# A change to a kernel

A Trainium2 kernel in Tile. Each change is traced through the code before it is run; then its result is given, and at the end why.

## The inputs

From the reference program:

~~~python
D_MODEL = 2048
BATCH = 1
SEQ = 256
DEPTH = 1
HEAD_DIM = 128
MIX_WIDTH = D_MODEL
MOBA_WIDTH = MIX_WIDTH // 2
MOBA_HEADS = MOBA_WIDTH // HEAD_DIM
MOBA_BLOCK = 256
MOBA_TOPK = 3
MOBA_QCHUNK = 32
DIFF_WIDTH = MIX_WIDTH - MOBA_WIDTH
DIFF_V_DIM = 2 * HEAD_DIM
DIFF_HEADS = DIFF_WIDTH // DIFF_V_DIM
DIFF_QK_DIM = HEAD_DIM
DIFF_QK_WIDTH = DIFF_HEADS * 2 * DIFF_QK_DIM
DIFF_QBLOCK = 128
IN_SIZES = (MOBA_WIDTH, MOBA_WIDTH, MOBA_WIDTH, DIFF_QK_WIDTH, DIFF_QK_WIDTH, DIFF_WIDTH)
IN_WIDTH = sum(IN_SIZES)
N_GROUPS = 4
EXPERTS_PER_GROUP = 8
N_EXPERTS = N_GROUPS * EXPERTS_PER_GROUP
EXPERT_TOPK = 2
D_EXPERT = D_MODEL // 4
RMS_EPS = 1e-6
ALIBI_MAX_BIAS = 8.0
kernel_name = "hymba_moba_diffattn_hmoe"
_drawn_inputs = setup_inputs
def setup_inputs(seed: int = 0) -> dict:
    key = jax.random.key(seed)
    ks = jax.random.split(key, 20)
    f32 = jnp.float32
    nrm = lambda k, shape, s: jax.random.normal(k, shape, f32) * s
    L = DEPTH
    return {
        "x": jax.random.normal(ks[0], (BATCH, SEQ, D_MODEL), f32),
        "norm_mix_w": 1.0 + nrm(ks[1], (L, D_MODEL), 0.02),
        "w_in": nrm(ks[2], (L, D_MODEL, IN_WIDTH), D_MODEL ** -0.5),
        "lambda_q1": nrm(ks[3], (L, DIFF_QK_DIM), 0.1),
        "lambda_k1": nrm(ks[4], (L, DIFF_QK_DIM), 0.1),
        "lambda_q2": nrm(ks[5], (L, DIFF_QK_DIM), 0.1),
        "lambda_k2": nrm(ks[6], (L, DIFF_QK_DIM), 0.1),
        "diff_subln_w": 1.0 + nrm(ks[7], (L, DIFF_V_DIM), 0.02),
        "w_out": nrm(ks[8], (L, MIX_WIDTH, D_MODEL), MIX_WIDTH ** -0.5),
        "norm_ffn_w": 1.0 + nrm(ks[9], (L, D_MODEL), 0.02),
        "w_router_group": nrm(ks[10], (L, D_MODEL, N_GROUPS), D_MODEL ** -0.5),
        "b_router_group": nrm(ks[11], (L, N_GROUPS), 0.01),
        "w_router_expert": nrm(ks[12], (L, D_MODEL, N_EXPERTS), D_MODEL ** -0.5),
        "b_router_expert": nrm(ks[13], (L, N_EXPERTS), 0.01),
        "w_gate": nrm(ks[14], (L, N_EXPERTS, D_MODEL, D_EXPERT), D_MODEL ** -0.5),
        "w_up": nrm(ks[15], (L, N_EXPERTS, D_MODEL, D_EXPERT), D_MODEL ** -0.5),
        "w_down": nrm(ks[16], (L, N_EXPERTS, D_EXPERT, D_MODEL), D_EXPERT ** -0.5),
        "norm_final_w": 1.0 + nrm(ks[17], (D_MODEL,), 0.02),
    }
def setup_inputs(seed=0):
    import zlib
    import numpy as np
    out = dict(_drawn_inputs(seed))
    spreads = {}
    factors = {'b_router_group': 8.0,
     'b_router_expert': 11.331,
     'norm_final_w': 22.642,
     'diff_subln_w': 3.133,
     'norm_ffn_w': 3.766}
    for name, (base, spread) in spreads.items():
        noise = np.random.default_rng([zlib.crc32(name.encode()), seed]).standard_normal(out[name].shape)
        drawn = base * np.exp(spread * noise) if base else spread * noise
        out[name] = __import__('jax').numpy.asarray(drawn.astype(out[name].dtype))
    for name, factor in factors.items():
        out[name] = (out[name] * factor).astype(out[name].dtype)
    return out
~~~

## The kernel

This version passes the check below. Parts that the changes do not touch are left out, as marked.

~~~python
from contextlib import ExitStack
import concourse.bass as bass
import concourse.tile as tile
from concourse import mybir
from concourse.bass import ds
from concourse.masks import make_identity
from concourse._compat import with_exitstack
F32 = mybir.dt.float32
F32R = mybir.dt.float32r
BF16 = mybir.dt.bfloat16
I32 = mybir.dt.int32
AF = mybir.ActivationFunctionType
ALU = mybir.AluOpType
AX = mybir.AxisListType
PSUM = bass.MemoryType.PSUM
P = 128
T = 256
NTT = T // P
D = 2048
NK = D // P
W_IN = 6144
CH = 512
NDC = D // CH
EPS = 1e-6
LAMBDA_INIT = 0.8 - 0.6
QSCALE = P ** -0.5
MASK = -1e30
NE = 32
NGRP = 4
EPG = 8
F = 512
NF = F // P
C = 32
EB = 4
NITEM = 16
N_RING = 12
QA, KA, VA, QB, KB, VB = (i * 1024 for i in range(6))
def row_broadcast(src, offset, n):
    return bass.AP(tensor=src.tensor, offset=src.offset + offset, ap=[[0, P], [1, n]])
@with_exitstack
def hybrid_trunk_kernel(ctx: ExitStack, tc: tile.TileContext, x, norm_mix_w, w_in, lambda_q1, lambda_k1,
                        lambda_q2, lambda_k2, diff_subln_w, w_out, norm_ffn_w, w_router_group,
                        b_router_group, w_router_expert, b_router_expert, w_gate, w_up, w_down,
                        norm_final_w, out):
    nc = tc.nc
    x, out, w_in, w_out = x[0], out[0], w_in[0], w_out[0]
    w_gate, w_up, w_down = w_gate[0], w_up[0], w_down[0]
    const = ctx.enter_context(tc.tile_pool(name="const", bufs=1))
    big = ctx.enter_context(tc.tile_pool(name="big", bufs=1))
    work = ctx.enter_context(tc.tile_pool(name="work", bufs=2))
    psum = ctx.enter_context(tc.tile_pool(name="psum", bufs=4, space=PSUM))
    uid = [0]
    def nm(s):
        uid[0] += 1
        return f"{s}_{uid[0]}"
    def ps(tag, shape):
        return psum.tile(shape, F32, tag=tag, name=nm("ps" + tag), bufs=4)
    def wt(tag, shape, dtype=F32, bufs=2):
        return work.tile(shape, dtype, tag=tag, name=nm(tag), bufs=bufs)
    def ring(shape, dtype=F32):
        return big.tile(shape, dtype, tag="ring", name=nm("ring"), bufs=N_RING)
    def ct(shape, name, dtype=F32):
        return const.tile(shape, dtype, name=name)
    def rsqrt(dst, v, tag):
        n = list(dst.shape)
        t = wt(tag, n, bufs=1)
        nc.vector.tensor_scalar(dst.bitcast(I32), v.bitcast(I32), -0.5, 1597463007.0, op0=ALU.mult, op1=ALU.add)
        for _ in range(3):
            nc.vector.tensor_mul(t, dst, dst)
            nc.vector.tensor_mul(t, t, v)
            nc.vector.tensor_scalar(t, t, -0.5, 1.5, op0=ALU.mult, op1=ALU.add)
            nc.vector.tensor_mul(dst, dst, t)
    xa = const.tile([P, NTT, D], F32, name="xa")
    x_v = x.rearrange("(a p) d -> p a d", p=P)
    def load_x(c):
        nc.sync.dma_start(xa[:, :, c * CH:(c + 1) * CH], x_v[:, :, c * CH:(c + 1) * CH])
    load_x(0)
    rows = wt("junk", [34, P], bufs=1)
    nc.scalar.dma_start(rows[0:16, :], norm_mix_w[0].rearrange("(k p) -> k p", p=P))
    nc.scalar.dma_start(rows[16:18, :], diff_subln_w[0].rearrange("(k p) -> k p", p=P))
    nc.scalar.dma_start(rows[18:34, :], norm_ffn_w[0].rearrange("(k p) -> k p", p=P))
    ident = ct([P, P], "ident")
    make_identity(nc, ident)
    cols = ct([P, 34], "cols")
    pc = ps("B", [P, 34])
    nc.tensor.transpose(pc, rows, ident[0:34, 0:34])
    nc.vector.tensor_copy(cols, pc)
    nmix, nsub, nffn = cols[:, 0:16], cols[:, 16:18], cols[:, 18:34]
    xh = [ring([P, 8, T], F32R) for _ in range(2)]
    xl = [ring([P, 8, T], F32R) for _ in range(2)]
    ssx = ct([P, NTT, NDC], "ssx")
    def x_chunk(c):
        for kp in range(2 * c, 2 * c + 2):
            pt = ps("B", [P, 2, T])
            for k in range(2):
                kt = 2 * kp + k
                for t in range(NTT):
                    nc.tensor.transpose(pt[:, k, t * P:(t + 1) * P], xa[:, t, kt * P:(kt + 1) * P], ident)
            for k in range(2):
                kt = 2 * kp + k
                h, l = xh[kt // 8][:, kt % 8, :], xl[kt // 8][:, kt % 8, :]
                nc.scalar.activation(h, pt[:, k, :], AF.Copy, scale=nmix[:, kt:kt + 1])
                nc.vector.scalar_tensor_tensor(l, pt[:, k, :], nmix[:, kt:kt + 1], h.bitcast(F32),
                                               op0=ALU.mult, op1=ALU.subtract)
    def x_stats(c):
        for t in range(NTT):
            junk = wt("junk", [P, CH], bufs=1)
            nc.scalar.activation(junk, xa[:, t, c * CH:(c + 1) * CH], AF.Square,
                                 accum_out=ssx[:, t, c:c + 1])
    def load_w(src, k0, c0, nk=4, parts=1):
        piece = ring([P, nk, CH])
        n = nk // parts
        for i in range(parts):
            nc.sync.dma_start(piece[:, i * n:(i + 1) * n, :],
                              src[(k0 + i * n) * P:(k0 + (i + 1) * n) * P, c0:c0 + CH]
                              .rearrange("(k p) c -> p k c", p=P))
        return piece
    def product(pts, lh, ll, piece, first, last):
        for kp in range(2):
            whl = wt("w8", [P, 2, 2, CH], F32R)
            wh, wl = whl[:, 0], whl[:, 1]
            w = piece[:, 2 * kp:2 * kp + 2, :]
            nc.scalar.activation(wh, w, AF.Copy)
            nc.vector.tensor_tensor(wl, w, wh.bitcast(F32), op=ALU.subtract)
            for k in range(2):
                kt = 2 * kp + k
                st, sp = first and kt == 0, last and kt == 3
                for t in range(NTT):
                    nc.tensor.matmul(pts[t], lh(kt, t), wh[:, k, :], start=st, stop=False)
                    nc.tensor.matmul(pts[t], lh(kt, t), wl[:, k, :], start=False, stop=False)
                    nc.tensor.matmul(pts[t], ll(kt, t), wh[:, k, :], start=False, stop=sp)
    def x_lhs(tiles, q):
        return lambda kt, t: tiles[(4 * q + kt) // 8][:, (4 * q + kt) % 8, t * P:(t + 1) * P]
    rstd = ct([P, NTT], "rstd")
    rstdq = ct([P, NTT], "rstdq")
    def make_rstd():
        v = wt("var", [P, NTT], bufs=1)
        nc.vector.tensor_reduce(v, ssx, axis=AX.X, op=ALU.add)
        nc.vector.tensor_scalar(v, v, 1.0 / D, EPS, op0=ALU.mult, op1=ALU.add)
        rsqrt(rstd, v, "rsq_a")
        nc.vector.tensor_scalar(rstdq, rstd, QSCALE, None, op0=ALU.mult)
    def project(col0, dst, scale, first=False):
        pts = [ps("A", [P, CH]) for _ in range(NTT)]
        for q in range(4):
            if first and q > 0:
                load_x(q)
            piece = load_w(w_in, 4 * q, col0, parts=2 if first and q == 0 else 1)
            if first:
                x_chunk(q)
            product(pts, x_lhs(xh, q), x_lhs(xl, q), piece, q == 0, q == 3)
        if first:
            for q in range(4):
                x_stats(q)
            make_rstd()
        for t in range(NTT):
            nc.scalar.activation(dst[:, t, :], pts[t], AF.Copy, scale=scale[:, t:t + 1])
    dist = ct([P, 3 * P], "dist")
    lam = ct([P, 1], "lam")
    def attention_consts():
        nc.gpsimd.iota(dist[:, 0:P], pattern=[[1, P]], base=0, channel_multiplier=-1,
                       allow_small_or_imprecise_dtypes=True)
        nc.gpsimd.iota(dist[:, P:3 * P], pattern=[[1, T]], base=-P, channel_multiplier=-1,
                       allow_small_or_imprecise_dtypes=True)
        nc.gpsimd.affine_select(dist[:, 0:P], dist[:, 0:P], pattern=[[-1, P]], compare_op=ALU.is_ge,
                                fill=MASK, base=0, channel_multiplier=1)
        nc.gpsimd.affine_select(dist[:, P:3 * P], dist[:, P:3 * P], pattern=[[-1, T]], compare_op=ALU.is_ge,
                                fill=MASK, base=P, channel_multiplier=1)
        lv = wt("junk", [P, 4, P], bufs=1)
        for i, v in enumerate((lambda_q1, lambda_q2, lambda_k1, lambda_k2)):
            nc.scalar.dma_start(lv[:, i, :], row_broadcast(v, 0, P))
        nc.vector.tensor_mul(lv[:, 0:2, :], lv[:, 0:2, :], lv[:, 2:4, :])
        ls = wt("lams", [P, 2], bufs=1)
        nc.vector.tensor_reduce(ls, lv[:, 0:2, :], axis=AX.X, op=ALU.add)
        nc.scalar.activation(ls, ls, AF.Exp)
        nc.vector.tensor_sub(lam, ls[:, 0:1], ls[:, 1:2])
        nc.vector.tensor_scalar(lam, lam, LAMBDA_INIT, None, op0=ALU.add)
    QT = (slice(0, P), slice(P, 3 * P))
    def bias_of(slope):
        b = wt("bias", [P, 3 * P])
        nc.gpsimd.tensor_scalar(b, dist, slope, None, op0=ALU.mult)
        return b
    def softmax(qk, c0, bias):
        pt = ps("B", [P, 2, T])
        for i in range(2):
# ... lines 185 to 188 left out
        sc = ps("B", [P, 3 * P])
# ... lines 190 to 192 left out
        mx = wt("smax", [P, NTT], bufs=4)
# ... lines 194 to 203 left out
    def transposed(pr):
        pt = ps("B", [P, 3, P])
        for i in range(3):
            nc.tensor.transpose(pt[:, i, :], pr[:, i * P:(i + 1) * P], ident)
        aT = wt("aT", [P, 3, P])
        nc.scalar.activation(aT, pt, AF.Copy)
        return aT
    def moba_head(qk, v, j, slope, mx, ft):
        pr, rs = softmax(qk, j * P, bias_of(slope))
        for t in range(NTT):
            nc.vector.tensor_scalar(pr[:, QT[t]], pr[:, QT[t]], rs[:, t:t + 1], None, op0=ALU.mult)
        aT = transposed(pr)
        po = ps("B", [P, T])
        nc.tensor.matmul(po, v[:, 0, j * P:(j + 1) * P], aT[:, 0:2, :].rearrange("p a t -> p (a t)"),
                         start=True, stop=False)
        nc.tensor.matmul(po[:, P:T], v[:, 1, j * P:(j + 1) * P], aT[:, 2, :], start=False, stop=True)
        nc.scalar.activation(mx[:, 0, ft, :], po, AF.Copy)
        nc.vector.tensor_tensor(mx[:, 1, ft, :], po, mx[:, 0, ft, :].bitcast(F32), op=ALU.subtract)
    def diff_head(qk, v, j, slope, mx, ft):
        bias = bias_of(slope)
        p1, r1 = softmax(qk, 2 * j * P, bias)
# ... lines 225 to 232 left out
        po = ps("B", [P, NTT, 2 * P])
# ... lines 234 to 247 left out
        pt = ps("B", [P, 2, T])
# ... lines 249 to 256 left out
    def projections(cq, ck, cv, first=False):
        qk = big.tile([P, 2, NTT, CH], F32, tag="qk", name=nm("qk"), bufs=2)
        v = big.tile([P, NTT, CH], F32, tag="v", name=nm("v"), bufs=2)
        project(cq, qk[:, 0], rstdq, first)
        project(ck, qk[:, 1], rstd)
        project(cv, v, rstd)
        return qk, v
    def attention(kind, half, qk, v):
        mx = big.tile([P, 2, 4, T], F32R, tag="mx", name=nm("mx"), bufs=3)
        if kind == "diff":
            for j in range(2):
                diff_head(qk, v, j, 2.0 ** (-2 * (2 * half + j + 1)), mx, 2 * j)
        else:
            for j in range(4):
                moba_head(qk, v, j, 2.0 ** (-(4 * half + j + 1)), mx, j)
        return mx
    def out_product(mx, ft0, done=None):
        for dc in range(NDC):
            pts = [ps("A", [P, CH]) for _ in range(NTT)]
            piece = load_w(w_out, ft0, dc * CH)
            product(pts, lambda kt, t: mx[:, 0, kt, t * P:(t + 1) * P],
                    lambda kt, t: mx[:, 1, kt, t * P:(t + 1) * P], piece, True, True)
            for t in range(NTT):
                xs = xa[:, t, dc * CH:(dc + 1) * CH]
                nc.vector.tensor_add(xs, xs, pts[t])
            if done is not None:
                done(dc)
    wrs = ct([P, NK, 36], "wrs")
    bias36 = ct([P, 36], "bias36")
    nfp = ct([P, NK], "nfp")
    iota1 = ct([P, P], "iota1")
    desc8 = ct([P, NE], "desc8")
    desc4 = ct([P, NGRP], "desc4")
    sel36 = ct([P, 36], "sel36")
    before = ct([P, P], "before", BF16)
    ones = ct([P, P], "ones", BF16)
    upto = ct([NE, NE], "upto")
    def router_consts():
        nc.gpsimd.dma_start(wrs[:, :, 0:4], w_router_group[0].rearrange("(k p) g -> p k g", p=P))
        nc.gpsimd.dma_start(wrs[:, :, 4:36], w_router_expert[0].rearrange("(k p) g -> p k g", p=P))
        nc.vector.tensor_tensor(wrs, wrs, nffn[:, :, None].to_broadcast([P, NK, 36]), op=ALU.mult)
        nc.gpsimd.dma_start(bias36[:, 0:4], row_broadcast(b_router_group, 0, 4))
        nc.gpsimd.dma_start(bias36[:, 4:36], row_broadcast(b_router_expert, 0, NE))
        nc.gpsimd.dma_start(nfp, norm_ffn_w[0].rearrange("(p k) -> p k", k=NK))
        kw = dict(allow_small_or_imprecise_dtypes=True)
        nc.gpsimd.iota(iota1, pattern=[[1, P]], base=1, channel_multiplier=0, **kw)
        nc.gpsimd.iota(desc8, pattern=[[0, NGRP], [-1, EPG]], base=EPG, channel_multiplier=0, **kw)
        nc.gpsimd.iota(desc4, pattern=[[-1, NGRP]], base=NGRP, channel_multiplier=0, **kw)
        nc.vector.tensor_add(sel36, ident[:, 0:36], ident[:, 64:100])
        nc.vector.memset(ones, 1.0)
        nc.gpsimd.affine_select(before, ones, pattern=[[1, P]], compare_op=ALU.is_gt, fill=0.0,
                                base=0, channel_multiplier=-1)
        ones_f = wt("ones_f", [NE, NE], bufs=1)
        nc.vector.memset(ones_f, 1.0)
        nc.gpsimd.affine_select(upto, ones_f, pattern=[[1, NE]], compare_op=ALU.is_ge, fill=0.0,
                                base=0, channel_multiplier=-1)
    ss2 = ct([P, NTT, NDC], "ss2")
    pl = [None]
    def router_chunk(dc):
        if dc == 0:
            pl[0] = ps("B", [P, T])
        for kp in range(2 * dc, 2 * dc + 2):
            pt = ps("B", [P, 2, T])
# ... lines 320 to 333 left out
    rstd2 = ct([P, NTT], "rstd2")
    hp = []
    comb = ct([P, NTT, NGRP, EPG], "comb")
    mask = ct([P, NTT, NGRP, EPG], "mask", BF16)
    posm = ct([P, NTT, NE], "posm")
    def bc(ap, shape):
        while len(ap.shape) < len(shape):
            ap = ap[..., None]
        return ap.to_broadcast(shape)
    def route():
        v = wt("var", [P, NTT], bufs=1)
        nc.vector.tensor_reduce(v, ss2, axis=AX.X, op=ALU.add)
        nc.vector.tensor_scalar(v, v, 1.0 / D, EPS, op0=ALU.mult, op1=ALU.add)
        rsqrt(rstd2, v, "rsq_a")
        lgT = wt("qkT", [P, T])
        nc.vector.memset(lgT, 0.0)
        for k in range(2):
            nc.vector.tensor_copy(lgT[64 * k:64 * k + 36, :], pl[0][64 * k:64 * k + 36, :])
        for t in range(NTT):
            h = big.tile([P, NK, P], F32, tag="mx", name=nm("hp"), bufs=3)
            nc.scalar.activation(h, xa[:, t, :].rearrange("t (p k) -> t k p", k=NK), AF.Copy,
                                 scale=rstd2[:, t:t + 1])
            hp.append(h)
        pg = ps("B", [P, NTT, 36])
        for t in range(NTT):
            nc.tensor.matmul(pg[:, t, :], lgT[:, t * P:(t + 1) * P], sel36, start=True, stop=True)
        lg = wt("lg", [P, NTT, 36], bufs=1)
        for t in range(NTT):
            nc.vector.scalar_tensor_tensor(lg[:, t, :], pg[:, t, :], rstd2[:, t:t + 1], bias36,
                                           op0=ALU.mult, op1=ALU.add)
        S4, S8 = [P, NTT, NGRP], [P, NTT, NGRP, EPG]
        def r4(name):
            return wt("r_" + name, S4, bufs=1)
        def r8(name):
            return wt("r_" + name, S8, bufs=1)
        d8 = desc8[:, None, :].to_broadcast([P, NTT, NE])
        def flat(ap):
            return ap.rearrange("p a g e -> p a (g e)")
        ex = wt("r_ex", [P, NTT, 2, NGRP], bufs=1)
        el = lg[:, :, 4:36].rearrange("p a (g e) -> p a g e", e=EPG)
        m1 = r4("m1")
        nc.vector.tensor_reduce(m1, el, axis=AX.X, op=ALU.max)
        es = r8("es")
        nc.vector.tensor_tensor(es, el, bc(m1, S8), op=ALU.subtract)
        oh1 = r8("oh1")
        nc.vector.scalar_tensor_tensor(flat(oh1), flat(es), 0.0, d8, op0=ALU.is_equal, op1=ALU.mult)
        q1 = r4("q1")
        nc.vector.tensor_reduce(q1, oh1, axis=AX.X, op=ALU.max)
        nc.vector.tensor_tensor(oh1, oh1, bc(q1, S8), op=ALU.is_equal)
        nc.vector.scalar_tensor_tensor(flat(es), flat(oh1), MASK, flat(es), op0=ALU.mult, op1=ALU.add)
        m2 = ex[:, :, 1, :]
        nc.vector.tensor_reduce(m2, es, axis=AX.X, op=ALU.max)
# ... lines 386 to 389 left out
        oh2 = r8("oh2")
        nc.vector.tensor_tensor(oh2, es, bc(m2, S8), op=ALU.is_equal)
        nc.vector.tensor_tensor(flat(oh2), flat(oh2), d8, op=ALU.mult)
        nc.vector.tensor_reduce(q1, oh2, axis=AX.X, op=ALU.max)
        nc.vector.tensor_tensor(oh2, oh2, bc(q1, S8), op=ALU.is_equal)
        ohg = r4("ohg")
        nc.vector.scalar_tensor_tensor(ohg, gs, 0.0, desc4[:, None, :].to_broadcast(S4),
                                       op0=ALU.is_equal, op1=ALU.mult)
        nc.vector.tensor_reduce(gm, ohg, axis=AX.X, op=ALU.max)
        nc.vector.tensor_tensor(ohg, ohg, bc(gm, S4), op=ALU.is_equal)
        both = r8("both")
        nc.vector.tensor_add(both, oh1, oh2)
        nc.vector.tensor_tensor(mask, both, bc(ohg, S8), op=ALU.mult)
        pp = ps("B", [P, NTT, NE])
        m_of = [mask[:, t].rearrange("p g e -> p (g e)") for t in range(NTT)]
        nc.tensor.matmul(pp[:, 0, :], before, m_of[0], start=True, stop=True)
        nc.tensor.matmul(pp[:, 1, :], ones, m_of[0], start=True, stop=False)
        nc.tensor.matmul(pp[:, 1, :], before, m_of[1], start=False, stop=True)
        nc.vector.scalar_tensor_tensor(posm, pp, 1.0, mask.rearrange("p a g e -> p a (g e)"),
                                       op0=ALU.add, op1=ALU.mult)
        nc.scalar.activation(ex, ex, AF.Exp)
        gsum = wt("r_gsum", [P, NTT], bufs=1)
        nc.vector.tensor_reduce(gsum, ex[:, :, 0, :], axis=AX.X, op=ALU.add)
        w1, w2 = r4("w1"), r4("w2")
        nc.vector.tensor_scalar(w1, ex[:, :, 1, :], 1.0, None, op0=ALU.add)
        nc.vector.tensor_tensor(w1, w1, bc(gsum, S4), op=ALU.mult)
        nc.vector.reciprocal(w1, w1)
        nc.vector.tensor_mul(w1, w1, ohg)
        nc.vector.tensor_mul(w2, w1, ex[:, :, 1, :])
        nc.vector.tensor_tensor(comb, oh1, bc(w1, S8), op=ALU.mult)
        nc.vector.tensor_tensor(oh2, oh2, bc(w2, S8), op=ALU.mult)
# ... lines 421 to 424 left out
    def overflow_table():
        pcn = ps("B", [NE, 1])
        for t in range(NTT):
            nc.tensor.matmul(pcn, mask[:, t].rearrange("p g e -> p (g e)"), ones[:, 0:1],
                             start=t == 0, stop=t == NTT - 1)
        n = wt("o_n", [NE, 1], bufs=1)
        nc.vector.tensor_copy(n, pcn)
        ext = wt("o_ext", [NE, 2], bufs=1)
        nc.vector.tensor_scalar(ext[:, 0:1], n, float(C), None, op0=ALU.is_gt)
        nc.vector.tensor_scalar(ext[:, 1:2], n, float(C + P), None, op0=ALU.is_gt)
        nc.vector.tensor_add(n, ext[:, 0:1], ext[:, 1:2])
        rhs = wt("o_rhs", [NE, 2, NE], bufs=1)
        nc.vector.tensor_copy(rhs[:, 0, :], upto)
        nc.vector.tensor_copy(rhs[:, 1, :], ident[0:NE, 0:NE])
        lhs = wt("bias", [NE, P])
        nc.vector.tensor_copy(lhs, n.to_broadcast([NE, P]))
        po = ps("B", [P, 2, NE])
        nc.tensor.matmul(po, lhs, rhs, start=True, stop=True)
        cum = wt("o_cum", [P, 2, NE], bufs=1)
        nc.vector.tensor_copy(cum, po)
        S = [P, NITEM, NE]
        idx = iota1[:, 0:NITEM]
        hit = wt("junk", S, bufs=1)
        nc.vector.tensor_tensor(hit, cum[:, 0:1, :].to_broadcast(S), bc(idx, S), op=ALU.is_lt)
        fe = wt("o_fe", [P, NITEM], bufs=1)
        nc.vector.tensor_reduce(fe, hit, axis=AX.X, op=ALU.add)
        nc.vector.tensor_scalar(fe, fe, float(NE - 1), None, op0=ALU.min)
        nc.vector.tensor_copy(item_e, fe[0:1, :])
        nc.vector.tensor_copy(nitem, cum[0:1, 0, NE - 1:NE])
        nc.vector.tensor_tensor(hit, hit, cum[:, 1:2, :].to_broadcast(S), op=ALU.mult)
        nc.vector.tensor_reduce(fe, hit, axis=AX.X, op=ALU.add)
        nc.vector.tensor_sub(fe, idx, fe)
        nc.vector.tensor_scalar(item_r, fe, -float(P), float(P - C), op0=ALU.mult, op1=ALU.add)
    def gather(sel):
        hT = big.tile([P, NK, P], F32, tag="qk", name=nm("hT"), bufs=2)
        for g in range(4):
            pt = ps("B", [P, 4, P])
            for k in range(4):
                for t in range(NTT):
                    nc.tensor.matmul(pt[:, k, :], hp[t][:, 4 * g + k, :], sel[:, t, :],
                                     start=t == 0, stop=t == NTT - 1)
            nc.vector.tensor_tensor(hT[:, 4 * g:4 * g + 4, :], pt, bc(nfp[:, 4 * g:4 * g + 4], [P, 4, P]),
                                    op=ALU.mult)
        return hT
    def scatter_matrix(sel, weight, wshape):
        sw = wt("prob", [P, NTT, P], bufs=3)
        nc.vector.tensor_tensor(sw.rearrange("p a (j s) -> p a j s", j=wshape[2]),
                                sel.rearrange("p a (j s) -> p a j s", j=wshape[2]), weight, op=ALU.mult)
        pt = ps("B", [P, T])
        for t in range(NTT):
            nc.tensor.transpose(pt[:, t * P:(t + 1) * P], sw[:, t, :], ident)
        swT = wt("aT", [P, T])
        nc.scalar.activation(swT, pt, AF.Copy)
        return swT
    def scatter(swT, y):
        for t in range(NTT):
            for dc in range(NDC):
                po = ps("A", [P, CH])
                nc.tensor.matmul(po, swT[:, t * P:(t + 1) * P], y[:, dc * CH:(dc + 1) * CH],
                                 start=True, stop=True)
                xs = xa[:, t, dc * CH:(dc + 1) * CH]
                nc.vector.tensor_add(xs, xs, po)
    def silu_mul(a, u, shape):
        e = wt("bias", shape)
        nc.scalar.activation(e, a, AF.Exp, scale=-1.0)
        nc.vector.tensor_scalar(e, e, 1.0, None, op0=ALU.add)
        nc.vector.reciprocal(e, e)
        act = wt("ob", shape)
        nc.vector.tensor_tensor(act, e, a, op=ALU.mult)
        nc.vector.tensor_tensor(act, act, u, op=ALU.mult)
        return act
    def gu_view(w, e):
        return w[e].rearrange("(p k) f -> p k f", k=NK)
    def d_view(e):
        return w_down[e].rearrange("(f p) d -> p f d", p=P)
    def load_expert(e):
        g, u = [], []
        for i in range(4):
            for lst, w in ((g, w_gate), (u, w_up)):
                piece = ring([P, 4, F])
                nc.sync.dma_start(piece, gu_view(w, e)[:, 4 * i:4 * i + 4, :])
                lst.append(piece)
        d = []
        for f in range(NF):
            piece = ring([P, D])
            nc.sync.dma_start(piece, d_view(e)[:, f, :])
            d.append(piece)
        return g, u, d
    def expert(hT, j, weights, y):
        g, u, d = weights
        H = F // 2
        pgu = ps("B", [P, H])
        for k in range(NK):
            for i, w in enumerate((g, u)):
                for h in range(2):
                    q = 32 * (2 * i + h)
                    nc.tensor.matmul(pgu[q:q + C, :], hT[:, k, j * C:(j + 1) * C],
                                     w[k // 4][:, k % 4, h * H:(h + 1) * H], start=k == 0, stop=k == NK - 1)
        gu = wt("qkT", [P, H])
        nc.scalar.activation(gu, pgu, AF.Copy)
        pt = ps("B", [P, 2, 4, C])
        for c in range(2):
            nc.tensor.transpose(pt[:, c], gu[:, c * P:(c + 1) * P], ident)
        act = silu_mul(pt[:, :, 0:2, :], pt[:, :, 2:4, :], [P, 2, 2, C])
        py = ps("B", [P, CH])
        for f in range(NF):
            for dc in range(NDC):
                nc.tensor.matmul(py[32 * dc:32 * dc + C, :], act[:, f % 2, f // 2, :],
                                 d[f][:, dc * CH:(dc + 1) * CH], start=f == 0, stop=f == NF - 1)
        for dc in range(NDC):
            dst = y[j * C:(j + 1) * C, dc * CH:(dc + 1) * CH]
            if dc % 2:
                nc.vector.tensor_copy(dst, py[32 * dc:32 * dc + C, :])
            else:
                nc.scalar.activation(dst, py[32 * dc:32 * dc + C, :], AF.Copy)
    def select(first_e):
        sel = wt("prob", [P, NTT, P], bufs=3)
        shape = [P, NTT, EB, C]
        nc.vector.tensor_tensor(sel.rearrange("p a (j s) -> p a j s", j=EB),
                                iota1[:, None, None, 0:C].to_broadcast(shape),
                                bc(posm[:, :, first_e:first_e + EB], shape), op=ALU.is_equal)
        return sel
    comb_f = comb.rearrange("p a g e -> p a (g e)")
    def expert_group(first_e, weights):
        shape = [P, NTT, EB, C]
        sel = select(first_e)
        hT = gather(sel)
        swT = scatter_matrix(sel, bc(comb_f[:, :, first_e:first_e + EB], shape), shape)
        y = wt("w8", [P, D])
        for j in range(EB):
            expert(hT, j, weights(first_e + j), y)
        scatter(swT, y)
    def overflow_item(i):
        e = nc.values_load(item_e[0:1, ds(i, 1)], min_val=0, max_val=NE - 1)
        pos = wt("o_pos", [P, NTT, 1], bufs=1)
        cw = wt("o_cw", [P, NTT, 1], bufs=1)
        sh = wt("o_sh", [P, 1], bufs=1)
        nc.vector.tensor_copy(pos, posm[:, :, ds(e, 1)])
        nc.vector.tensor_copy(cw, comb_f[:, :, ds(e, 1)])
        nc.vector.tensor_copy(sh, item_r[:, ds(i, 1)])
        nc.vector.tensor_scalar(pos, pos, sh, None, op0=ALU.add)
        sel = wt("prob", [P, NTT, P], bufs=3)
        shape = [P, NTT, 1, P]
        nc.vector.tensor_tensor(sel, iota1[:, None, :].to_broadcast([P, NTT, P]),
                                pos.to_broadcast([P, NTT, P]), op=ALU.is_equal)
        hT = gather(sel)
        swT = scatter_matrix(sel, bc(cw, shape), shape)
        pa, pu = ps("A", [P, F]), ps("A", [P, F])
        for q in range(4):
            for pt, w in ((pa, w_gate), (pu, w_up)):
                piece = ring([P, 4, F])
                nc.sync.dma_start(piece, w[ds(e, 1)].rearrange("o (p k) f -> p (o k) f", k=NK)[:, 4 * q:4 * q + 4, :])
                for k in range(4):
                    kt = 4 * q + k
                    nc.tensor.matmul(pt, hT[:, kt, :], piece[:, k, :], start=kt == 0, stop=kt == NK - 1)
        acts = []
        for pt in (pa, pu):
            s = big.tile([P, F], F32, tag="v", name=nm("s"), bufs=2)
            nc.scalar.activation(s, pt, AF.Copy)
            acts.append(s)
        pts = [ps("A", [P, NF, P]) for _ in range(2)]
        for s, pt in zip(acts, pts):
            for f in range(NF):
                nc.tensor.transpose(pt[:, f, :], s[:, f * P:(f + 1) * P], ident)
        sg = acts[0].rearrange("p (f s) -> p f s", f=NF)
        act = acts[1].rearrange("p (f s) -> p f s", f=NF)
        nc.scalar.activation(sg, pts[0], AF.Exp, scale=-1.0)
        nc.vector.tensor_scalar(sg, sg, 1.0, None, op0=ALU.add)
        nc.vector.reciprocal(sg, sg)
        nc.vector.tensor_tensor(act, sg, pts[0], op=ALU.mult)
        nc.vector.tensor_tensor(act, act, pts[1], op=ALU.mult)
        py = [ps("A", [P, CH]) for _ in range(NDC)]
        for f in range(NF):
            piece = ring([P, D])
            nc.sync.dma_start(piece, w_down[ds(e, 1)].rearrange("o (f p) d -> p (o f) d", p=P)[:, f, :])
            for dc in range(NDC):
                nc.tensor.matmul(py[dc], act[:, f, :], piece[:, dc * CH:(dc + 1) * CH],
                                 start=f == 0, stop=f == NF - 1)
        y = wt("w8", [P, D])
        for dc in range(NDC):
            nc.scalar.activation(y[:, dc * CH:(dc + 1) * CH], py[dc], AF.Copy)
        scatter(swT, y)
    ssf = ct([P, NTT, NDC], "ssf")
    def final_norm(wfin):
        for t in range(NTT):
            for dc in range(NDC):
                junk = wt("junk", [P, CH], bufs=1)
                nc.scalar.activation(junk, xa[:, t, dc * CH:(dc + 1) * CH], AF.Square,
                                     accum_out=ssf[:, t, dc:dc + 1])
            v = wt("varf", [P, 1])
            nc.vector.tensor_reduce(v, ssf[:, t, :], axis=AX.X, op=ALU.add)
            nc.vector.tensor_scalar(v, v, 1.0 / D, EPS, op0=ALU.mult, op1=ALU.add)
            r = wt("rstdf", [P, 1])
            rsqrt(r, v, "rsq_f")
            for dc in range(NDC):
                s = slice(dc * CH, (dc + 1) * CH)
                nc.vector.scalar_tensor_tensor(xa[:, t, s], xa[:, t, s], r, wfin[:, s],
                                               op0=ALU.mult, op1=ALU.mult)
                nc.sync.dma_start(out[t * P:(t + 1) * P, s], xa[:, t, s])
    qkv = projections(QB, KB, VB, first=True)
    attention_consts()
    router_consts()
    mx0 = attention("diff", 0, *qkv)
    qkv = projections(QB + CH, KB + CH, VB + CH)
    mx1 = attention("diff", 1, *qkv)
    out_product(mx0, 8)
    qkv = projections(QA, KA, VA)
    mx2 = attention("moba", 0, *qkv)
    out_product(mx1, 12)
    qkv = projections(QA + CH, KA + CH, VA + CH)
    mx3 = attention("moba", 1, *qkv)
    out_product(mx2, 0)
    out_product(mx3, 4, router_chunk)
    route()
    overflow_table()
    for e in range(0, NE - EB, EB):
        expert_group(e, load_expert)
    wfin = big.tile([P, D], F32, tag="mx", name="wfin", bufs=3)
    nc.gpsimd.dma_start(wfin, row_broadcast(norm_final_w, 0, D))
    expert_group(NE - EB, load_expert)
    n = nc.values_load(nitem, min_val=0, max_val=NITEM)
    with tc.For_i(0, n, 1) as i:
        overflow_item(i)
    final_norm(wfin)
_INS = ['x', 'norm_mix_w', 'w_in', 'lambda_q1', 'lambda_k1', 'lambda_q2', 'lambda_k2', 'diff_subln_w', 'w_out',
        'norm_ffn_w', 'w_router_group', 'b_router_group', 'w_router_expert', 'b_router_expert', 'w_gate', 'w_up',
        'w_down', 'norm_final_w']
_OUTS = [((1, 256, 2048), 'float32')]
def kernel(**inputs):
    import numpy as _np
    import concourse.bacc as _bacc
    import concourse.tile as _tile
    from concourse import mybir as _mybir
# ... lines 658 to 660 left out
    for name in _INS:
        a = _np.ascontiguousarray(inputs[name])
        arrays[f"in_{name}_dram"] = a
        args.append(nc.dram_tensor(f"in_{name}_dram", a.shape, _mybir.dt.from_np(a.dtype), kind="ExternalInput").ap())
    for i, (shape, dtype) in enumerate(_OUTS):
        dt = _mybir.dt.from_np(_np.dtype(dtype))
        args.append(nc.dram_tensor(f"out_{i}_dram", shape, dt, kind="ExternalOutput").ap())
    with _tile.TileContext(nc) as tc:
        hybrid_trunk_kernel(tc, *args)
    r = _run(nc, [arrays], core_ids=[0])
    got = tuple(r.results[0][f"out_{i}_dram"] for i in range(len(_OUTS)))
    return got[0]
~~~

## The check

Each version is built for the chip and then run in the instruction-level simulator with its race detector on. The run must end, and the outputs must be finite and agree with the reference within bounds. A version can fail by a data race, a semaphore race, a deadlock, NaN or inf, wrong values, a read of memory that it has not written, or a refusal by the build. The simulator fills memory that was never written with NaN and refuses most reads of bytes that still belong to an earlier tile. Tile gives a tile its slot at its first write; tiles of one tag take their slots in the order in which the code first writes them, while other ready work may be reordered; a deadlock over slots is found when the kernel is built. The race detector takes semaphore waits and drains, with what follows from them, as order. Queue order serves between TensorE's matmuls and transposes, except in the row-tile case below; on another engine it does not order a compute instruction's write after an earlier compute instruction's read, whatever the distance. It also counts as data races, when nothing orders them, two engines on one PSUM bank and 32-partition quadrant, reads included; two matmuls from different row tiles of one tiling mode into one bank and quadrant; and two Pool instructions in which different Q7 cores both read or both write the same 16 partitions, the cores being counted from each operand's start partition. A wait on an engine's compute instruction covers its earlier compute instructions. Most reads of SBUF or PSUM bytes last written under another tensor's name are refused, padding included.

## Change 1, to the kernel above

~~~diff
--- before.py
+++ after.py
@@ -1,3 +1,4 @@
+from collections import deque
 from contextlib import ExitStack
 import concourse.bass as bass
 import concourse.tile as tile
@@ -33,7 +34,8 @@
 C = 32
 EB = 4
 NITEM = 16
-N_RING = 12
+N_RING = 9
+N_LATE = 4
 QA, KA, VA, QB, KB, VB = (i * 1024 for i in range(6))
 def row_broadcast(src, offset, n):
     return bass.AP(tensor=src.tensor, offset=src.offset + offset, ap=[[0, P], [1, n]])
@@ -48,6 +50,7 @@
     const = ctx.enter_context(tc.tile_pool(name="const", bufs=1))
     big = ctx.enter_context(tc.tile_pool(name="big", bufs=1))
     work = ctx.enter_context(tc.tile_pool(name="work", bufs=2))
+    slot_pool = ctx.enter_context(tc.tile_pool(name="slots", bufs=1))
     psum = ctx.enter_context(tc.tile_pool(name="psum", bufs=4, space=PSUM))
     uid = [0]
     def nm(s):
@@ -57,8 +60,12 @@
         return psum.tile(shape, F32, tag=tag, name=nm("ps" + tag), bufs=4)
     def wt(tag, shape, dtype=F32, bufs=2):
         return work.tile(shape, dtype, tag=tag, name=nm(tag), bufs=bufs)
-    def ring(shape, dtype=F32):
-        return big.tile(shape, dtype, tag="ring", name=nm("ring"), bufs=N_RING)
+    slots = deque()
+    def add_slots(pool, n):
+        slots.extendleft(reversed([pool.tile([P, D], F32, name=nm("slot")) for _ in range(n)]))
+    def ring(k):
+        slots.append(slots.popleft())
+        return slots[-1].rearrange("p (k c) -> p k c", k=k)
     def ct(shape, name, dtype=F32):
         return const.tile(shape, dtype, name=name)
     def rsqrt(dst, v, tag):
@@ -70,24 +77,35 @@
             nc.vector.tensor_mul(t, t, v)
             nc.vector.tensor_scalar(t, t, -0.5, 1.5, op0=ALU.mult, op1=ALU.add)
             nc.vector.tensor_mul(dst, dst, t)
+    def load(dst, src):
+        tc.keep_in_program_order(nc.sync.dma_start(dst, src))
     xa = const.tile([P, NTT, D], F32, name="xa")
     x_v = x.rearrange("(a p) d -> p a d", p=P)
     def load_x(c):
-        nc.sync.dma_start(xa[:, :, c * CH:(c + 1) * CH], x_v[:, :, c * CH:(c + 1) * CH])
+        load(xa[:, :, c * CH:(c + 1) * CH], x_v[:, :, c * CH:(c + 1) * CH])
     load_x(0)
-    rows = wt("junk", [34, P], bufs=1)
-    nc.scalar.dma_start(rows[0:16, :], norm_mix_w[0].rearrange("(k p) -> k p", p=P))
-    nc.scalar.dma_start(rows[16:18, :], diff_subln_w[0].rearrange("(k p) -> k p", p=P))
-    nc.scalar.dma_start(rows[18:34, :], norm_ffn_w[0].rearrange("(k p) -> k p", p=P))
     ident = ct([P, P], "ident")
     make_identity(nc, ident)
-    cols = ct([P, 34], "cols")
-    pc = ps("B", [P, 34])
-    nc.tensor.transpose(pc, rows, ident[0:34, 0:34])
-    nc.vector.tensor_copy(cols, pc)
-    nmix, nsub, nffn = cols[:, 0:16], cols[:, 16:18], cols[:, 18:34]
-    xh = [ring([P, 8, T], F32R) for _ in range(2)]
-    xl = [ring([P, 8, T], F32R) for _ in range(2)]
+    ones_r = ct([P, P], "ones_r")
+    nc.vector.memset(ones_r, 1.0)
+    cols = ct([P, 2, 22], "cols")
+    def columns(i, vectors, eng):
+        n = sum(v.shape[1] for v in vectors) // P
+        rows = wt("rows", [n, P], bufs=1)
+        r = 0
+        for v in vectors:
+            k = v.shape[1] // P
+            eng.dma_start(rows[r:r + k, :], v[0].rearrange("(k p) -> k p", p=P))
+            r += k
+        pc = ps("B", [P, n])
+        nc.tensor.transpose(pc, rows, ident[0:n, 0:n])
+        nc.vector.tensor_copy(cols[:, i, 0:n], pc)
+    columns(0, [norm_mix_w], nc.scalar)
+    nmix, nffn, nsub = cols[:, 0, 0:16], cols[:, 1, 0:16], cols[:, 1, 16:18]
+    add_slots(slot_pool, N_RING)
+    x_scope = ExitStack()
+    x_pool = x_scope.enter_context(tc.tile_pool(name="xT", bufs=1))
+    xh, xl = ([x_pool.tile([P, 8, T], F32R, name=nm("xT")) for _ in range(2)] for _ in range(2))
     ssx = ct([P, NTT, NDC], "ssx")
     def x_chunk(c):
         for kp in range(2 * c, 2 * c + 2):
@@ -105,15 +123,15 @@
     def x_stats(c):
         for t in range(NTT):
             junk = wt("junk", [P, CH], bufs=1)
-            nc.scalar.activation(junk, xa[:, t, c * CH:(c + 1) * CH], AF.Square,
-                                 accum_out=ssx[:, t, c:c + 1])
+            tc.keep_in_program_order(
+                nc.scalar.activation(junk, xa[:, t, c * CH:(c + 1) * CH], AF.Square,
+                                     accum_out=ssx[:, t, c:c + 1]))
     def load_w(src, k0, c0, nk=4, parts=1):
-        piece = ring([P, nk, CH])
+        piece = ring(nk)
         n = nk // parts
         for i in range(parts):
-            nc.sync.dma_start(piece[:, i * n:(i + 1) * n, :],
-                              src[(k0 + i * n) * P:(k0 + (i + 1) * n) * P, c0:c0 + CH]
-                              .rearrange("(k p) c -> p k c", p=P))
+            load(piece[:, i * n:(i + 1) * n, :],
+                 src[(k0 + i * n) * P:(k0 + (i + 1) * n) * P, c0:c0 + CH].rearrange("(k p) c -> p k c", p=P))
         return piece
     def product(pts, lh, ll, piece, first, last):
         for kp in range(2):
@@ -165,13 +183,13 @@
                                 fill=MASK, base=0, channel_multiplier=1)
         nc.gpsimd.affine_select(dist[:, P:3 * P], dist[:, P:3 * P], pattern=[[-1, T]], compare_op=ALU.is_ge,
                                 fill=MASK, base=P, channel_multiplier=1)
-        lv = wt("junk", [P, 4, P], bufs=1)
-        for i, v in enumerate((lambda_q1, lambda_q2, lambda_k1, lambda_k2)):
-            nc.scalar.dma_start(lv[:, i, :], row_broadcast(v, 0, P))
-        nc.vector.tensor_mul(lv[:, 0:2, :], lv[:, 0:2, :], lv[:, 2:4, :])
+        columns(1, [norm_ffn_w, diff_subln_w, lambda_q1, lambda_q2, lambda_k1, lambda_k2], nc.gpsimd)
+        lv = wt("lamv", [P, 2], bufs=1)
+        nc.vector.tensor_mul(lv, cols[:, 1, 18:20], cols[:, 1, 20:22])
+        pv = ps("B", [P, 2])
+        nc.tensor.matmul(pv, ones_r, lv, start=True, stop=True)
         ls = wt("lams", [P, 2], bufs=1)
-        nc.vector.tensor_reduce(ls, lv[:, 0:2, :], axis=AX.X, op=ALU.add)
-        nc.scalar.activation(ls, ls, AF.Exp)
+        nc.scalar.activation(ls, pv, AF.Exp)
         nc.vector.tensor_sub(lam, ls[:, 0:1], ls[:, 1:2])
         nc.vector.tensor_scalar(lam, lam, LAMBDA_INIT, None, op0=ALU.add)
     QT = (slice(0, P), slice(P, 3 * P))
@@ -262,7 +280,7 @@
         project(cv, v, rstd)
         return qk, v
     def attention(kind, half, qk, v):
-        mx = big.tile([P, 2, 4, T], F32R, tag="mx", name=nm("mx"), bufs=3)
+        mx = big.tile([P, 2, 4, T], F32R, tag="mx", name=nm("mx"), bufs=2)
         if kind == "diff":
             for j in range(2):
                 diff_head(qk, v, j, 2.0 ** (-2 * (2 * half + j + 1)), mx, 2 * j)
@@ -292,12 +310,12 @@
     ones = ct([P, P], "ones", BF16)
     upto = ct([NE, NE], "upto")
     def router_consts():
-        nc.gpsimd.dma_start(wrs[:, :, 0:4], w_router_group[0].rearrange("(k p) g -> p k g", p=P))
-        nc.gpsimd.dma_start(wrs[:, :, 4:36], w_router_expert[0].rearrange("(k p) g -> p k g", p=P))
-        nc.vector.tensor_tensor(wrs, wrs, nffn[:, :, None].to_broadcast([P, NK, 36]), op=ALU.mult)
-        nc.gpsimd.dma_start(bias36[:, 0:4], row_broadcast(b_router_group, 0, 4))
-        nc.gpsimd.dma_start(bias36[:, 4:36], row_broadcast(b_router_expert, 0, NE))
-        nc.gpsimd.dma_start(nfp, norm_ffn_w[0].rearrange("(p k) -> p k", k=NK))
+        load(wrs[:, :, 0:4], w_router_group[0].rearrange("(k p) g -> p k g", p=P))
+        load(wrs[:, :, 4:36], w_router_expert[0].rearrange("(k p) g -> p k g", p=P))
+        nc.gpsimd.tensor_tensor(wrs, wrs, nffn[:, :, None].to_broadcast([P, NK, 36]), op=ALU.mult)
+        load(bias36[:, 0:4], row_broadcast(b_router_group, 0, 4))
+        load(bias36[:, 4:36], row_broadcast(b_router_expert, 0, NE))
+        load(nfp, norm_ffn_w[0].rearrange("(p k) -> p k", k=NK))
         kw = dict(allow_small_or_imprecise_dtypes=True)
         nc.gpsimd.iota(iota1, pattern=[[1, P]], base=1, channel_multiplier=0, **kw)
         nc.gpsimd.iota(desc8, pattern=[[0, NGRP], [-1, EPG]], base=EPG, channel_multiplier=0, **kw)
@@ -350,10 +368,12 @@
         for k in range(2):
             nc.vector.tensor_copy(lgT[64 * k:64 * k + 36, :], pl[0][64 * k:64 * k + 36, :])
         for t in range(NTT):
-            h = big.tile([P, NK, P], F32, tag="mx", name=nm("hp"), bufs=3)
-            nc.scalar.activation(h, xa[:, t, :].rearrange("t (p k) -> t k p", k=NK), AF.Copy,
-                                 scale=rstd2[:, t:t + 1])
-            hp.append(h)
+            hp.append(big.tile([P, NK, P], F32, tag="mx", name=nm("hp"), bufs=2))
+        for g in range(4):
+            for t in range(NTT):
+                nc.scalar.activation(hp[t][:, 4 * g:4 * g + 4, :],
+                                     xa[:, t, :].rearrange("t (p k) -> t k p", k=NK)[:, 4 * g:4 * g + 4, :],
+                                     AF.Copy, scale=rstd2[:, t:t + 1])
         pg = ps("B", [P, NTT, 36])
         for t in range(NTT):
             nc.tensor.matmul(pg[:, t, :], lgT[:, t * P:(t + 1) * P], sel36, start=True, stop=True)
@@ -407,6 +427,11 @@
         nc.tensor.matmul(pp[:, 1, :], before, m_of[1], start=False, stop=True)
         nc.vector.scalar_tensor_tensor(posm, pp, 1.0, mask.rearrange("p a g e -> p a (g e)"),
                                        op0=ALU.add, op1=ALU.mult)
+        return ex, oh1, oh2, ohg
+    def route_weights(ex, oh1, oh2, ohg):
+        S4, S8 = [P, NTT, NGRP], [P, NTT, NGRP, EPG]
+        def r4(name):
+            return wt("r_" + name, S4, bufs=1)
         nc.scalar.activation(ex, ex, AF.Exp)
         gsum = wt("r_gsum", [P, NTT], bufs=1)
         nc.vector.tensor_reduce(gsum, ex[:, :, 0, :], axis=AX.X, op=ALU.add)
@@ -457,7 +482,7 @@
         nc.vector.tensor_scalar(item_r, fe, -float(P), float(P - C), op0=ALU.mult, op1=ALU.add)
     def gather(sel):
         hT = big.tile([P, NK, P], F32, tag="qk", name=nm("hT"), bufs=2)
-        for g in range(4):
+        def quarter(g):
             pt = ps("B", [P, 4, P])
             for k in range(4):
                 for t in range(NTT):
@@ -465,7 +490,7 @@
                                      start=t == 0, stop=t == NTT - 1)
             nc.vector.tensor_tensor(hT[:, 4 * g:4 * g + 4, :], pt, bc(nfp[:, 4 * g:4 * g + 4], [P, 4, P]),
                                     op=ALU.mult)
-        return hT
+        return hT, quarter
     def scatter_matrix(sel, weight, wshape):
         sw = wt("prob", [P, NTT, P], bufs=3)
         nc.vector.tensor_tensor(sw.rearrange("p a (j s) -> p a j s", j=wshape[2]),
@@ -497,24 +522,28 @@
         return w[e].rearrange("(p k) f -> p k f", k=NK)
     def d_view(e):
         return w_down[e].rearrange("(f p) d -> p f d", p=P)
-    def load_expert(e):
-        g, u = [], []
+    def load_expert(e, n_now=12):
+        parts, todo = ([], [], []), []
+        def one(lst, src):
+            piece = ring(src.shape[1])
+            load(piece, src)
+            lst.append(piece)
         for i in range(4):
-            for lst, w in ((g, w_gate), (u, w_up)):
-                piece = ring([P, 4, F])
-                nc.sync.dma_start(piece, gu_view(w, e)[:, 4 * i:4 * i + 4, :])
-                lst.append(piece)
-        d = []
+            for lst, w in ((parts[0], w_gate), (parts[1], w_up)):
+                todo.append((lst, gu_view(w, e)[:, 4 * i:4 * i + 4, :]))
         for f in range(NF):
-            piece = ring([P, D])
-            nc.sync.dma_start(piece, d_view(e)[:, f, :])
-            d.append(piece)
-        return g, u, d
-    def expert(hT, j, weights, y):
-        g, u, d = weights
+            todo.append((parts[2], d_view(e)[:, f:f + 1, :]))
+        for t in todo[:n_now]:
+            one(*t)
+        rest = todo[n_now:]
+        return parts if not rest else (*parts, lambda: [one(*t) for t in rest])
+    def expert_act(hT, j, weights, quarter=None):
+        g, u = weights[:2]
         H = F // 2
         pgu = ps("B", [P, H])
         for k in range(NK):
+            if quarter is not None and k % 4 == 0:
+                quarter(k // 4)
             for i, w in enumerate((g, u)):
                 for h in range(2):
                     q = 32 * (2 * i + h)
@@ -525,12 +554,18 @@
         pt = ps("B", [P, 2, 4, C])
         for c in range(2):
             nc.tensor.transpose(pt[:, c], gu[:, c * P:(c + 1) * P], ident)
-        act = silu_mul(pt[:, :, 0:2, :], pt[:, :, 2:4, :], [P, 2, 2, C])
+        return silu_mul(pt[:, :, 0:2, :], pt[:, :, 2:4, :], [P, 2, 2, C])
+    def expert_down(act, weights):
+        if len(weights) > 3:
+            weights[3]()
+        d = weights[2]
         py = ps("B", [P, CH])
         for f in range(NF):
             for dc in range(NDC):
                 nc.tensor.matmul(py[32 * dc:32 * dc + C, :], act[:, f % 2, f // 2, :],
-                                 d[f][:, dc * CH:(dc + 1) * CH], start=f == 0, stop=f == NF - 1)
+                                 d[f][:, 0, dc * CH:(dc + 1) * CH], start=f == 0, stop=f == NF - 1)
+        return py
+    def place(py, j, y):
         for dc in range(NDC):
             dst = y[j * C:(j + 1) * C, dc * CH:(dc + 1) * CH]
             if dc % 2:
@@ -545,14 +580,20 @@
                                 bc(posm[:, :, first_e:first_e + EB], shape), op=ALU.is_equal)
         return sel
     comb_f = comb.rearrange("p a g e -> p a (g e)")
-    def expert_group(first_e, weights):
+    def expert_group(first_e, loaded, after_first=None, last=False):
         shape = [P, NTT, EB, C]
         sel = select(first_e)
-        hT = gather(sel)
-        swT = scatter_matrix(sel, bc(comb_f[:, :, first_e:first_e + EB], shape), shape)
+        hT, quarter = gather(sel)
         y = wt("w8", [P, D])
+        swT = None
         for j in range(EB):
-            expert(hT, j, weights(first_e + j), y)
+            w = loaded.pop(first_e + j, None) or load_expert(first_e + j)
+            act = expert_act(hT, j, w, quarter if j == 0 else None)
+            if j == 0:
+                if after_first is not None:
+                    after_first()
+                swT = scatter_matrix(sel, bc(comb_f[:, :, first_e:first_e + EB], shape), shape)
+            place(expert_down(act, w), j, y)
         scatter(swT, y)
     def overflow_item(i):
         e = nc.values_load(item_e[0:1, ds(i, 1)], min_val=0, max_val=NE - 1)
@@ -567,13 +608,15 @@
         shape = [P, NTT, 1, P]
         nc.vector.tensor_tensor(sel, iota1[:, None, :].to_broadcast([P, NTT, P]),
                                 pos.to_broadcast([P, NTT, P]), op=ALU.is_equal)
-        hT = gather(sel)
+        hT, quarter = gather(sel)
+        for g in range(4):
+            quarter(g)
         swT = scatter_matrix(sel, bc(cw, shape), shape)
         pa, pu = ps("A", [P, F]), ps("A", [P, F])
         for q in range(4):
             for pt, w in ((pa, w_gate), (pu, w_up)):
-                piece = ring([P, 4, F])
-                nc.sync.dma_start(piece, w[ds(e, 1)].rearrange("o (p k) f -> p (o k) f", k=NK)[:, 4 * q:4 * q + 4, :])
+                piece = ring(4)
+                load(piece, w[ds(e, 1)].rearrange("o (p k) f -> p (o k) f", k=NK)[:, 4 * q:4 * q + 4, :])
                 for k in range(4):
                     kt = 4 * q + k
                     nc.tensor.matmul(pt, hT[:, kt, :], piece[:, k, :], start=kt == 0, stop=kt == NK - 1)
@@ -595,10 +638,10 @@
         nc.vector.tensor_tensor(act, act, pts[1], op=ALU.mult)
         py = [ps("A", [P, CH]) for _ in range(NDC)]
         for f in range(NF):
-            piece = ring([P, D])
-            nc.sync.dma_start(piece, w_down[ds(e, 1)].rearrange("o (f p) d -> p (o f) d", p=P)[:, f, :])
+            piece = ring(1)
+            load(piece, w_down[ds(e, 1)].rearrange("o (f p) d -> p (o f) d", p=P)[:, f:f + 1, :])
             for dc in range(NDC):
-                nc.tensor.matmul(py[dc], act[:, f, :], piece[:, dc * CH:(dc + 1) * CH],
+                nc.tensor.matmul(py[dc], act[:, f, :], piece[:, 0, dc * CH:(dc + 1) * CH],
                                  start=f == 0, stop=f == NF - 1)
         y = wt("w8", [P, D])
         for dc in range(NDC):
@@ -618,7 +661,7 @@
             rsqrt(r, v, "rsq_f")
             for dc in range(NDC):
                 s = slice(dc * CH, (dc + 1) * CH)
-                nc.vector.scalar_tensor_tensor(xa[:, t, s], xa[:, t, s], r, wfin[:, s],
+                nc.vector.scalar_tensor_tensor(xa[:, t, s], xa[:, t, s], r, wfin[dc // 2][:, (dc % 2) * CH:(dc % 2 + 1) * CH],
                                                op0=ALU.mult, op1=ALU.mult)
                 nc.sync.dma_start(out[t * P:(t + 1) * P, s], xa[:, t, s])
     qkv = projections(QB, KB, VB, first=True)
@@ -635,16 +678,30 @@
     mx3 = attention("moba", 1, *qkv)
     out_product(mx2, 0)
     out_product(mx3, 4, router_chunk)
-    route()
-    overflow_table()
-    for e in range(0, NE - EB, EB):
-        expert_group(e, load_expert)
-    wfin = big.tile([P, D], F32, tag="mx", name="wfin", bufs=3)
-    nc.gpsimd.dma_start(wfin, row_broadcast(norm_final_w, 0, D))
-    expert_group(NE - EB, load_expert)
+    x_scope.close()
+    late_pool = ctx.enter_context(tc.tile_pool(name="late", bufs=1))
+    add_slots(late_pool, N_LATE)
+    routed = route()
+    def after_first():
+        route_weights(*routed)
+        overflow_table()
+    expert_group(0, {}, after_first)
+    for e in range(EB, NE - EB, EB):
+        expert_group(e, {})
+    ahead = {NE - EB: load_expert(NE - EB, N_RING + N_LATE - 2)}
     n = nc.values_load(nitem, min_val=0, max_val=NITEM)
+    spare = [slots.popleft() for _ in range(2)]
+    kept = list(slots)
+    slots.clear()
+    slots.extend(spare)
     with tc.For_i(0, n, 1) as i:
         overflow_item(i)
+    slots.clear()
+    slots.extend(spare + kept)
+    wfin = [big.tile([P, D // 2], F32, tag="v", name=nm("wfin"), bufs=2) for _ in range(2)]
+    for i in range(2):
+        nc.gpsimd.dma_start(wfin[i], row_broadcast(norm_final_w, i * (D // 2), D // 2))
+    expert_group(NE - EB, ahead, last=True)
     final_norm(wfin)
 _INS = ['x', 'norm_mix_w', 'w_in', 'lambda_q1', 'lambda_k1', 'lambda_q2', 'lambda_k2', 'diff_subln_w', 'w_out',
         'norm_ffn_w', 'w_router_group', 'b_router_group', 'w_router_expert', 'b_router_expert', 'w_gate', 'w_up',
@@ -665,7 +722,7 @@
     for i, (shape, dtype) in enumerate(_OUTS):
         dt = _mybir.dt.from_np(_np.dtype(dtype))
         args.append(nc.dram_tensor(f"out_{i}_dram", shape, dt, kind="ExternalOutput").ap())
-    with _tile.TileContext(nc) as tc:
+    with _tile.TileContext(nc, schedule_with_timeline_sim=True) as tc:
         hybrid_trunk_kernel(tc, *args)
     r = _run(nc, [arrays], core_ids=[0])
     got = tuple(r.results[0][f"out_{i}_dram"] for i in range(len(_OUTS)))
~~~

### Trace

1. The hunks, in order.
- `N_RING` 12→9, `N_LATE = 4`; new pool `slots`.
- `ring(k)` rotates a Python deque of persistent `[P, D]` tiles (8 KiB per partition each) in place of the tag "ring".
- `load` wraps sync DMAs in `keep_in_program_order`.
- `columns()` fills `cols[P,2,22]` through tag "rows" and PSUM tag B; `ones_r` is new; `xh`, `xl` move to pool `xT`.
- `x_stats` is held in program order; `load_w` uses `ring(nk)`.
- Lambda comes from `cols[:,1,18:22]` and a ones matmul into `pv`.
- Tag "mx" drops from bufs 3 to 2 in `attention` and `route`.
- Router loads move to sync; the `wrs` multiply moves to GpSimd.
- `hp` is written in quarters; `route_weights` is split off.
- `gather` returns a `quarter` closure; `load_expert` can defer pieces; `expert` splits into act, down and place.
- `overflow_item` uses `ring(4)` and `ring(1)`.
- Tail: `x_scope.close()`, 4 late slots, a prefetch of expert 28, the loop on two spare slots, `wfin` as two "v" tiles, the last group after the loop.
- `schedule_with_timeline_sim=True`.

2. Does "mx" with two slots deadlock? Code order: `mx0`, `mx1`, `out_product(mx0)`, `mx2`, `out_product(mx1)`, `mx3`, `out_product(mx2)`, `out_product(mx3)`. `mx2` takes mx0's slot after `out_product(mx0, 8)`, which comes earlier in code. `mx3` needs `out_product(mx1, 12)`, also earlier. `hp[0]` and `hp[1]` need mx2 and mx3 released, and both products precede `route()`. `wfin` has left the tag. At most two tiles are live at once.

3. Ring in the attention phase. Each `load_w` takes one slot and `product` consumes it in the next line. A slot returns 9 calls later. The slots are persistent tiles, so the reload is a write-after-read on one tile, and Tile derives that edge from code order. The view `[P,4,512]` covers 2048 elements. Nothing is overwritten early here.

4. Columns. The first call has n = 2048/128 = 16. The second has (2048+256+4·128)/128 = 22 rows: ffn 0–15, subln 16–17, q1 18, q2 19, k1 20, k2 21. `lv = cols[18:20]*cols[20:22]` gives q1·k1 and q2·k2 per partition. The ones matmul sums over 128 partitions into every row, the same pairing as before. `nffn` and `nsub` are written in `attention_consts()`, which precedes `router_consts()` and the first `diff_head`. The GpSimd `tensor_tensor` has SBUF operands only. `cols[:,0,16:22]` stays unwritten and no printed line reads it.

5. `route_weights` deferred. For group 0, `select` reads `posm`, written inside `route`. At j = 0, `after_first()` runs before `scatter_matrix` reads `comb_f`. The tiles ex, oh1, oh2 and ohg have their own bufs=1 tags. `sel` ("prob", bufs 3) is live with `sw`, which makes two tiles. In tag B, `pgu` is first written after `quarter(0)`'s `pt`, and it coexists with one later `pt`, so 2 of 4 slots are in use. The tail of `route_weights`, `router_chunk`, `softmax` and `diff_head` is left out and is not judged.

6. Space. Ring plus x was 96 KiB and becomes 72 + 32 = 104 KiB. "mx" falls from 24 to 16 KiB, so the net change is zero apart from `ones_r` (512 B), "rows" (512 B) and small tiles. The late slots (32 KiB) are opened after `xT` (32 KiB) closes, and each is DMA-written under its own name before any read. Growth is about 1 KiB, and the full total cannot be formed from the printed lines.

7. Experts 0–27. The deque holds 13 slots. `load_expert(e)` takes 12 distinct slots. The next expert's loads are traced only after `place(expert_down(act, w), j, y)` of the current one, so each reload follows its readers in code. Expert 0 uses positions 0–11, expert 1 uses 12 and 0–10, and so on.

8. Prefetch of expert 28. Label the deque s0..s12 at this point. `load_expert(28, 11)` takes s0..s10:
- g0=s0, u0=s1, g1=s2, u1=s3, g2=s4, u2=s5, g3=s6, u3=s7
- d0=s8, d1=s9, d2=s10
- d3 is deferred to the lambda.

The deque becomes [s11, s12, s0..s10], so `spare` = [s11, s12] and `kept` = s0..s10. The loop body rotates s11 and s12 only, and each piece is consumed before the call after next. After the loop the deque is `spare + kept` = [s11, s12, s0, …].

9. Is a live weight overwritten in the last group?
- j = 0: `loaded.pop(28)` returns the 4-tuple, and `expert_act` reads s0..s7. `expert_down` calls `weights[3]()`, which loads d3 into s11 and appends it to `parts[2]`, the same list object as `weights[2]`. All four of d0..d3 are read.
- j = 1: `load_expert(29)` takes s12, s0..s10, after expert 28's matmuls in code.
- j = 2 and 3 repeat step 7.

No slot is reloaded before its readers.

10. The overflow loop now runs before the last group. Both only add into `xa`, so the order changes rounding only. `overflow_item` reads `comb_f`, `posm`, `item_e`, `item_r` and `nitem`, all written in `after_first` during group 0. It also reads `hp`, which stays live in "mx" until group 28; no other "mx" tile is made after it. The prefetched s0..s10 are untouched by the loop.

11. `wfin`. The "v" slot size is the largest tile of the tag, `[P,2,512]` = 4 KiB, and `[P,1024]` fp32 is also 4 KiB. Both slots are wanted after the loop's two `s` tiles, which are dead by the end of the body. Indexing: dc=0 → wfin[0][0:512]; dc=1 → wfin[0][512:1024]; dc=3 → wfin[1][512:1024], with source offset 1024, which gives norm elements 1536–2047. This matches `s`.

12. Can the program-order chain close a cycle? Every kept load waits only on readers earlier in code. For the first projection the order is x0, w, w, x1, w, …, then the `x_stats` activations, whose input `xa` is already loaded. If the activations share the chain with the loads, the next loads wait on Squares whose producers all precede them. The edges point backwards in code order, so no cycle forms. The Trainium skill does not say how this call behaves inside a dynamic loop; there the loads also depend only on earlier reads.

13. PSUM neighbours. `quarter(k//4)` matmuls fall between `pgu` accumulations but write a different live tile, so a different bank. The Trainium skill, "PSUM — Partial Sum Buffer", states that a first matmul clears bits only in its own bank and quadrants, so `pgu` keeps its bits. `pv` is read by ScalarE alone. `py` is still read by both engines on separate quadrants 32·dc.

14. Weighing. No printed line yields a certain fault. The riskiest new access is the deferred d3 load and the reloads after the loop. They are closed by `slots.extend(spare + kept)`, which puts s11 first, so d3 lands outside the prefetched s0..s10. Residual risks are SBUF placement of the late pool, and scheduling under the new ordering calls and the loop. The forecast is that the version passes.

Verdict before the run: it passes the check (chance of passing: 66 in 100).

### Result

The version passed the check.

## Why change 1 passed

A near version deadlocked:

~~~text
DeadlockException: Deadlock detected!
Tile ring_1168_7327 (needed by I-7242, BassTileLoopBlock from kernel.py::681) is waiting for a slot of tag 'ring' of pool 'big' (bufs=13); only 11 of that tag's slots are held (by ring_1143_7206, ring_1144_7208, ring_1145_7210, ring_1146_7212, ring_1147_7214, ring_1148_7216, ring_1149_7218, ring_1150_7220, ring_1151_7222, ring_1152_7224, ring_1153_7226), but this control-flow block can't start until as many are free as its body uses.
If the tiles on a line above must be live at the same time, raise bufs= for their tag or give some of them another tag.
  line 707, in kernel: with _tile.TileContext(nc) as tc:
~~~

From that version to this one (the hunks that bear on the fault; 8 others are left out):

~~~diff
--- before.py
+++ after.py
@@ -34,5 +35,6 @@
 EB = 4
 NITEM = 16
-N_RING = 13
+N_RING = 9
+N_LATE = 4
 QA, KA, VA, QB, KB, VB = (i * 1024 for i in range(6))
 def row_broadcast(src, offset, n):
@@ -58,6 +61,10 @@
     def wt(tag, shape, dtype=F32, bufs=2):
         return work.tile(shape, dtype, tag=tag, name=nm(tag), bufs=bufs)
-    def ring(shape, dtype=F32):
-        return big.tile(shape, dtype, tag="ring", name=nm("ring"), bufs=N_RING)
+    slots = deque()
+    def add_slots(pool, n):
+        slots.extendleft(reversed([pool.tile([P, D], F32, name=nm("slot")) for _ in range(n)]))
+    def ring(k):
+        slots.append(slots.popleft())
+        return slots[-1].rearrange("p (k c) -> p k c", k=k)
     def ct(shape, name, dtype=F32):
         return const.tile(shape, dtype, name=name)
@@ -630,8 +639,8 @@
         py = [ps("A", [P, CH]) for _ in range(NDC)]
         for f in range(NF):
-            piece = ring([P, D])
-            load(piece, w_down[ds(e, 1)].rearrange("o (f p) d -> p (o f) d", p=P)[:, f, :])
+            piece = ring(1)
+            load(piece, w_down[ds(e, 1)].rearrange("o (f p) d -> p (o f) d", p=P)[:, f:f + 1, :])
             for dc in range(NDC):
-                nc.tensor.matmul(py[dc], act[:, f, :], piece[:, dc * CH:(dc + 1) * CH],
+                nc.tensor.matmul(py[dc], act[:, f, :], piece[:, 0, dc * CH:(dc + 1) * CH],
                                  start=f == 0, stop=f == NF - 1)
         y = wt("w8", [P, D])
@@ -670,4 +679,7 @@
     out_product(mx2, 0)
     out_product(mx3, 4, router_chunk)
+    x_scope.close()
+    late_pool = ctx.enter_context(tc.tile_pool(name="late", bufs=1))
+    add_slots(late_pool, N_LATE)
     routed = route()
     def after_first():
@@ -677,8 +689,14 @@
     for e in range(EB, NE - EB, EB):
         expert_group(e, {})
-    ahead = {NE - EB: load_expert(NE - EB, N_RING - 2)}
+    ahead = {NE - EB: load_expert(NE - EB, N_RING + N_LATE - 2)}
     n = nc.values_load(nitem, min_val=0, max_val=NITEM)
+    spare = [slots.popleft() for _ in range(2)]
+    kept = list(slots)
+    slots.clear()
+    slots.extend(spare)
     with tc.For_i(0, n, 1) as i:
         overflow_item(i)
+    slots.clear()
+    slots.extend(spare + kept)
     wfin = [big.tile([P, D // 2], F32, tag="v", name=nm("wfin"), bufs=2) for _ in range(2)]
     for i in range(2):
@@ -705,5 +723,5 @@
         dt = _mybir.dt.from_np(_np.dtype(dtype))
         args.append(nc.dram_tensor(f"out_{i}_dram", shape, dt, kind="ExternalOutput").ap())
-    with _tile.TileContext(nc) as tc:
+    with _tile.TileContext(nc, schedule_with_timeline_sim=True) as tc:
         hybrid_trunk_kernel(tc, *args)
     r = _run(nc, [arrays], core_ids=[0])
~~~

The riskiest place is the prefetch of expert 28's weights, held across the dynamic loop. In the near version every weight piece was a new tile of tag "ring" with `bufs=N_RING` = 13. `load_expert(NE - EB, N_RING - 2)` took 11 slots, whose readers come after the loop, leaving 2 free. `overflow_item` creates 4·2 + 4 = 12 ring tiles in its body.

The deciding rule comes from the message: the block "can't start until as many are free as its body uses". The message does not print the count, but it exceeds the 2 free. The 11 held slots free only after the loop, so the build found a deadlock and produced no program.

In this version `ring(k)` rotates persistent tiles in a deque, 9 + 4 = 13, so the weight loads in the loop body request no slot. `spare = [slots.popleft() for _ in range(2)]` with `slots.extend(spare)` confines the loop to the two tiles that hold no prefetched piece. `slots.extend(spare + kept)` then sends the deferred twelfth piece into a spare tile. The kernel before the change held no ring tile across its loop, because its last `expert_group` came first. The pass is a simulator result; a chip run is not run.

The trace in hindsight. Steps 8 and 9 decided it: the prefetch fills s0..s10, the loop rotates s11 and s12, and the deferred d3 lands in s11. Step 10 is false in two details that do not change the result: `posm` is written inside `route()`, not in `after_first`, and `nitem` is read by `nc.values_load` before the loop, not by `overflow_item`. The trace did not test the rule that a loop block needs free slots for its body's tagged tiles. It holds for "ring" because that tag is gone; step 11 looked at "v" only after the loop. Step 5 rested on left-out lines of `route_weights`, step 6 on a partial space sum, and step 12 on a guess about `keep_in_program_order`. The pass settles placement of the late pool and the scheduling doubts for the build and simulator only.

To carry over. When tiles of a pool tag are held across a `For_i` loop, count the free slots of that tag against the tiles the loop body creates under it. When the pool tag is replaced by a hand-rotated list of persistent tiles, run the rotation by hand and confirm that the body and any deferred load land only on tiles that hold no live data.
